# A change to a kernel

A Trainium2 kernel in raw Bass. Each change is traced through the code before it is run; then its result is given, and at the end why.

## The inputs

From the reference program:

~~~python
D_MODEL = 2048
BATCH = 1
SEQ = 256
DEPTH = 1
HEAD_DIM = 128
N_HEADS = D_MODEL // HEAD_DIM
MIX_W = N_HEADS * HEAD_DIM
A_HEADS = 3 * N_HEADS // 8
C_HEADS = N_HEADS // 4
B_HEADS = N_HEADS - A_HEADS - C_HEADS
A_W = A_HEADS * HEAD_DIM
B_W = B_HEADS * HEAD_DIM
C_W = C_HEADS * HEAD_DIM
DIL_PATTERNS = ((128, 1), (512, 4), (2048, 16))
BAND_BLK = 128
NSA_KV = 2
NSA_GROUP = B_HEADS // NSA_KV
KV_W = NSA_KV * HEAD_DIM
CMP_LEN = 32
CMP_STRIDE = 16
SLC_LEN = 64
SLC_TOPN = 8
NSA_WINDOW = 512
FORCE = 1e4
MOBA_BLK = 256
MOBA_TOPK = 3
GATHER_QBLK = 16
REL_BUCKETS = 32
REL_MAX_DIST = 1024
PEER_HEADS = 8
PEER_NKEYS = 128
PEER_EXPERTS = PEER_NKEYS * PEER_NKEYS
PEER_DQ = 256
PEER_TOPK = 16
PEER_TOKBLK = 128
PLE_DIM = 256
EPS = 1e-6
PROJ_SPLITS = (A_W, A_W, A_W, B_W, KV_W, KV_W, KV_W, KV_W, KV_W, KV_W, 3 * B_HEADS, C_W, C_W, C_W)
PROJ_COLS = sum(PROJ_SPLITS)
PROJ_BOUNDS = tuple(int(c) for c in np.cumsum(PROJ_SPLITS)[:-1])
_drawn_inputs = setup_inputs
def setup_inputs(seed: int = 0) -> dict:
    key = jax.random.key(seed)
    k = jax.random.split(key, 20)
    f32 = jnp.float32
    def nrm(kk, shape, scale):
        return jax.random.normal(kk, shape, f32) * scale
    return {
        'x': nrm(k[0], (BATCH, SEQ, D_MODEL), 1.0),
        'p': nrm(k[1], (DEPTH, BATCH, SEQ, PLE_DIM), 1.0),
        'ln_mix': 1.0 + nrm(k[2], (DEPTH, D_MODEL), 0.02),
        'w_in': nrm(k[3], (DEPTH, D_MODEL, PROJ_COLS), D_MODEL ** -0.5),
        'cmp_wk': nrm(k[4], (DEPTH, CMP_LEN, HEAD_DIM, HEAD_DIM), (CMP_LEN * HEAD_DIM) ** -0.5),
        'cmp_wv': nrm(k[5], (DEPTH, CMP_LEN, HEAD_DIM, HEAD_DIM), (CMP_LEN * HEAD_DIM) ** -0.5),
        'cmp_pos': nrm(k[6], (DEPTH, CMP_LEN, HEAD_DIM), 0.1),
        'out_norm': 1.0 + nrm(k[7], (DEPTH, MIX_W), 0.02),
        'w_out': nrm(k[8], (DEPTH, MIX_W, D_MODEL), MIX_W ** -0.5),
        'rel_bias': nrm(k[9], (REL_BUCKETS, N_HEADS), 0.5),
        'ln_ffn': 1.0 + nrm(k[10], (DEPTH, D_MODEL), 0.02),
        'peer_wq': nrm(k[11], (DEPTH, D_MODEL, PEER_HEADS * PEER_DQ), D_MODEL ** -0.5),
        'peer_keys': nrm(k[12], (DEPTH, PEER_HEADS, 2, PEER_NKEYS, PEER_DQ // 2), (PEER_DQ // 2) ** -0.5),
        'peer_u': nrm(k[13], (DEPTH, PEER_EXPERTS, D_MODEL), D_MODEL ** -0.5),
        'peer_v': nrm(k[14], (DEPTH, PEER_EXPERTS, D_MODEL), PEER_HEADS ** -0.5),
        'ln_ple': 1.0 + nrm(k[15], (DEPTH, D_MODEL), 0.02),
        'ple_gate': nrm(k[16], (DEPTH, D_MODEL, D_MODEL), D_MODEL ** -0.5),
        'ple_proj': nrm(k[17], (DEPTH, PLE_DIM, D_MODEL), PLE_DIM ** -0.5),
        'ln_final': 1.0 + nrm(k[18], (D_MODEL,), 0.02),
    }
def setup_inputs(seed=0):
    import zlib
    import numpy as np
    out = dict(_drawn_inputs(seed))
    spreads = {}
    factors = {'out_norm': 2.83, 'ln_ffn': 8.617, 'ln_ple': 64.0, 'ln_final': 8.126}
    for name, (base, spread) in spreads.items():
        noise = np.random.default_rng([zlib.crc32(name.encode()), seed]).standard_normal(out[name].shape)
        drawn = base * np.exp(spread * noise) if base else spread * noise
        out[name] = __import__('jax').numpy.asarray(drawn.astype(out[name].dtype))
    for name, factor in factors.items():
        out[name] = (out[name] * factor).astype(out[name].dtype)
    return out
~~~

## The kernel

This version passes the check below. Parts that the changes do not touch are left out, as marked.

~~~python
import math
import numpy as np
import concourse.bass as bass
from concourse import mybir
SEQ, D, HD = 256, 2048, 128
P = 128
TT = SEQ // P
KT = D // P
A_H, B_H, C_H, KV = 6, 6, 4, 2
NH = A_H + B_H + C_H
GROUP = B_H // KV
GATES = 3 * B_H
# ... lines 13 to 15 left out
PEER_H, NKEYS, TOPK = 8, 128, 16
PLE = 256
BUCKETS, MAX_DIST = 32, 1024
EPS = 1e-6
# ... lines 20 to 27 left out
KCC, VCC = QC + C_H, QC + 2 * C_H
UNITS = VCC + C_H
# ... lines 30 to 35 stand in the diff
QUARTERS = 4
VCOL = D // QUARTERS
# ... lines 38 to 41 left out
TOKB = 4
# ... lines 43 to 71 left out
class Steps:
    def __init__(self, eng, sem):
        self.eng, self.sem, self.n, self.base = eng, sem, 0, 0
    def did(self, ins):
        ins.then_inc(self.sem, 1)
        self.n += 1
    def wait(self):
        self.eng.wait_ge(self.sem, self.base + self.n)
# ... lines 80 to 83 left out
        self.before, self.per_turn = self.n, per_turn
# ... lines 85 to 88 left out
def build(nc, x, p, ln_mix, w_in, cmp_wk, cmp_wv, cmp_pos, out_norm, w_out, rel_bias, ln_ffn, peer_wq,
          peer_keys, peer_u, peer_v, ln_ple, ple_gate, ple_proj, ln_final, table, out):
    fp32, f32r, i32, u32 = mybir.dt.float32, mybir.dt.float32r, mybir.dt.int32, mybir.dt.uint32
    ALU, ACT, AX = mybir.AluOpType, mybir.ActivationFunctionType, mybir.AxisListType
    base = -(-nc.sbuf_base // 64) * 64
    size = {fp32: 4, f32r: 4, i32: 4, u32: 4}
    def at(name, offset, shape, dt=fp32):
        return nc.alloc_sbuf_tensor_at(name, shape, dt, offset=base + offset)
# ... lines 97 to 103 left out
    KB = 1024
    hres = at("hres", 0, [P, TT, D])
# ... lines 106 to 108 left out
    raw = [at(f"raw{r}", (40 + 8 * r) * KB, [P, CHUNK_K, CHUNK_C]) for r in range(RING)]
    whi = [at(f"whi{b}", (72 + 8 * b) * KB, [P, CHUNK_K, CHUNK_C], f32r) for b in range(2)]
    wlo = [at(f"wlo{b}", (88 + 8 * b) * KB, [P, CHUNK_K, CHUNK_C], f32r) for b in range(2)]
# ... lines 112 to 118 left out
    gatest = at("gatest", o_att + 3072, [GATES, SEQ])
    pts = [at(f"pts{b}", o_att + 7680 + b * 1536, [P, RLEN]) for b in range(2)]
    diag = [at(f"diag{b}", o_att + 10752 + b * 1024, [P, TT, P]) for b in range(2)]
    wcmp = [at("wk_cmp", 72 * KB, [P, CMP_LEN, HD]), at("wv_cmp", 120 * KB, [P, CMP_LEN, HD])]
    osq = at("osq", 136 * KB, [P, A_H + C_H, SEQ])
# ... lines 124 to 132 stand in the diff
    ptile = at("ptile", 32 * KB, [P, TT, PLE])
# ... lines 134 to 139 stand in the diff
    hot1 = [[at(f"hot1_{t}_{b}", o_spread[t] + 2 * b * KB, [P, TOKB, NKEYS]) for b in range(HOTS[t])]
            for t in range(TT)]
    hot2 = [[at(f"hot2_{t}_{b}", o_spread[t] + 2 * (HOTS[t] + b) * KB, [P, TOKB, NKEYS]) for b in range(HOTS[t])]
# ... lines 143 to 173 left out
    ident = place("ident", [P, P])
# ... lines 175 to 184 left out
    ssq = place("ssq", [P, TT])
    rstd = place("rstd", [P, TT])
# ... lines 187 to 205 left out
    gaint = place("gaint", [P, 2, KT])
    ssqs = place("ssqs", [P, TT, D // CHUNK_C])
# ... lines 208 to 212 left out
    bank = [banks[:, b, :] for b in range(8)]
# ... lines 214 to 224 left out
    gain_in = sem("gain_in")
    norms = ["mix", "ffn", "ple", "fin"]
    norm_sq = {n: sem(f"{n}_squared") for n in norms[:3]}
    norm_root = {n: sem(f"{n}_root") for n in norms[:3]}
    norm_done = {n: sem(f"{n}_normed") for n in norms}
    tr_done = {n: sem(f"{n}_transposed") for n in norms[:3]}
    tr_hi = {n: sem(f"{n}_xthi") for n in norms[:3]}
    tr_lo = {n: sem(f"{n}_xtlo") for n in norms[:3]}
    stages = ["in", "out", "wq", "gate"]
    landed = [sem(f"weights_landed{r}") for r in range(RING)]
    hi_ready = {s: sem(f"{s}_whi") for s in stages}
    lo_ready = {s: sem(f"{s}_wlo") for s in stages}
# ... lines 237 to 243 stand in the diff
    gate_tr, gate_sb, cmp_tr = sem("gates_transposed"), sem("gates_copied"), sem("cmp_values_transposed")
    xcmp_ready, cmp_mm, cmp_sb = sem("xcmp_ready"), sem("cmp_mm"), sem("cmp_sb")
# ... lines 246 to 250 left out
    kt_mm, kt_sb, sc_mm, sc_sb = sem("keys_transposed"), sem("keys_copied"), sem("key_scores"), sem("key_scores_copied")
    routed, gate_exp = sem("expert_rows"), sem("gate_exp")
    s1_ready, s1_read, chosen, unpacked = sem("step_scores"), sem("step_scores_read"), sem("experts_chosen"), sem("choices_unpacked")
    pick_step, nbest_ready, x_copied = sem("pick_step"), sem("nbest_ready"), sem("x_in_psum")
    fetched = [sem(f"rows_fetched{r}") for r in range(GRING)]
# ... lines 256 to 266 left out
    U_FETCHES = PEER_H * TT * TOPK // GRING
# ... lines 268 to 270 left out
    fin_root, v_final, sums_added = sem("final_root"), sem("v_last_products"), sem("v_sums_added")
    ple_sq, gained, fin_done = sem("ple_squares"), sem("gain_applied"), [sem(f"final_half{h}") for h in range(2)]
# ... lines 273 to 281 stand in the diff
    for c, call in enumerate(CALLS):
        if call[7]:
            HEAD_ORD[call[4]] = len(HEAD_ORD)
    LAST = {c: call[4] for c, call in enumerate(CALLS) if call[8]}
# ... lines 286 to 293 left out
    PAIRS = PEER_STEPS // 2
    HALF = PAIRS // TT
# ... lines 296 to 302 left out
    with block:
        @block.sync
        def _(sp):
            for tt in range(TT):
                sp.dma_start(hres[:, tt, :], x[0, tt * P:(tt + 1) * P, :]).then_inc(x_in, 16)
            sp.dma_start(gain[:, :], ln_mix[0:1, :].partition_broadcast(P)).then_inc(gain_in, 16)
            def stream(stage, ngroups, first_group, gap, after=None):
                w = weights_of(stage)
                cols = ngroups * CHUNK_C
                c0 = first_group * CHUNK_C + gap
                view = w[0, :, c0:c0 + cols].rearrange("(h k q) c -> q h k c", q=P, k=CHUNK_K)
                def turn(i, peeled):
                    for r in range(RING):
                        if not peeled:
                            sp.wait_ge(lo_ready[stage], (first_group // 2 + i) * RING + r - RING + 1)
                        elif after:
                            sp.wait_ge(lo_ready[after], 2 * NG[after] - RING + r + 1)
# ... lines 320 to 323 left out
                        sp.dma_start(raw[r][:, :, :], view[:, half, :, bass.ds(col, CHUNK_C)])\
                            .then_inc(landed[r], 16)
# ... lines 326 to 329 left out
                if stage == "gate":
                    sp.wait_ge(clo_ready, NKEYS)
                    sp.wait_ge(pp_out, 16)
                    sp.dma_start(pp[:, :, :], ppdram).then_inc(pp_in, 16)
# ... lines 334 to 337 left out
            stream("in", QC // 2, 0, 0)
            stream("in", (UNITS - QC) // 2, QC // 2, GATES)
            sp.wait_ge(mm_done["in"], 2 * NG["in"])
            sp.wait_ge(gate_mm, 1)
            for w, sb in ((cmp_wk, wcmp[0]), (cmp_wv, wcmp[1])):
                sp.dma_start(sb[:, :, :], w[0].rearrange("l d e -> d l e")).then_inc(wcmp_in, 16)
            stream("out", NG["out"], 0, 0, after="in")
            sp.wait_ge(s_biased, 2 * NC_)
# ... lines 346 to 354 stand in the diff
            sp.dma_start(ppdram, pp_made[:, :, :]).then_inc(pp_out, 16)
            sp.wait_ge(routed, PEER_STEPS)
            sp.wait_ge(spread_sb[0], SPREADS)
            vview = peer_v[0].rearrange("(c q) d -> q c d", q=P)
            def v_load(c, r):
                sp.dma_start(vraw[r % VRING][:, :], vview[:, bass.ds(c, 1), 0:VBLK * VCOL]
                             .rearrange("q o d -> q (o d)")).then_inc(v_landed[r % VRING], 16)
            for c in range(VBODY):
                if c >= VRING:
                    sp.wait_ge(v_lo_mm, c - VRING + 1)
                v_load(c, c)
            with sp.Fori(1, V_TURNS) as i:
                for r in range(VBODY):
                    sp.wait_ge(v_lo_mm, VBODY * i + r - VRING + 1)
                    v_load(VBODY * i + r, r)
            sp.wait_ge(clo_ready, NKEYS - VRING)
            stream("gate", NG["gate"], 0, 0)
            sp.dma_start(gain[:, :], ln_final[None, :].partition_broadcast(P)).then_inc(gain_in, 16)
            for half in range(2):
                for tt in range(TT):
                    cols = slice(half * D // 2, (half + 1) * D // 2)
                    sp.wait_ge(fin_done[half], (tt + 1) * (half + 1))
                    sp.dma_start(out[0, tt * P:(tt + 1) * P, cols], xn[:, tt, cols]).then_inc(out_sem, 16)
            sp.wait_ge(out_sem, 16 * 2 * TT)
        @block.gpsimd
        def _(pool):
            pool.memset(ident[:, :], 0.0).then_inc(pool_step, 1)
# ... lines 382 to 397 left out
            def split_first_lo(stage):
                pool.wait_ge(hi_ready[stage], 1)
                pool.tensor_tensor(wlo[0][:, :, :], raw[0][:, :, :], whi[0][:, :, :].bitcast(fp32), ALU.subtract)\
                    .then_inc(lo_ready[stage], 1)
# ... lines 402 to 436 left out
            def name_experts(s, b):
# ... lines 438 to 452 left out
                ps.did(pool.tensor_copy(slot_row[:, slots], row4[:, :]))
# ... lines 454 to 456 left out
            def fetch(pairs, peeled, last=False):
                for b in range(2):
                    s = pairs * 2 + b
                    if not peeled and b == 0:
# ... lines 461 to 472 stand in the diff
                            if k == PICK_AT:
                                unpack(s + 1)
                            if k == PICK_AT + 1:
# ... lines 476 to 487 stand in the diff
            ps.leave(PAIRS - 2)
            fetch(PAIRS - 1, False, last=True)
            quarters = peer_v[0].rearrange("e (f c) -> (e f) c", f=QUARTERS)
            def v_fetch(i, half, first=False):
# ... lines 492 to 531 left out
            for g in range(NG["gate"] - 1):
                pool.wait_ge(ple_added, g + 1)
                cols = slice(g * CHUNK_C, (g + 1) * CHUNK_C)
# ... lines 535 to 537 left out
        def _(act):
            def norm_sums(name):
                act.activation(xn[:, 0, :], hres[:, 0, :], ACT.Square, accum_out=ssq[:, 0:1]).then_inc(norm_sq[name], 1)
                act.wait_ge(norm_root[name], 1)
                act.activation(rstd[:, :], ssq[:, :], ACT.Sqrt).then_inc(norm_root[name], 1)
            def take_hi(name):
                for b in range(8):
                    tt, kb = b // 4, b % 4
                    act.wait_ge(tr_done[name], b + 1)
                    act.copy(xthi[:, 4 * kb:4 * kb + 4, tt * P:(tt + 1) * P],
                             bank[2 + b % 4][:, :].rearrange("p (a t) -> p a t", a=4)).then_inc(tr_hi[name], 1)
            def split_hi(stage, turn, r, peeled):
                act.wait_ge(landed[r], 16 * (TURNS_BEFORE[stage] + turn + 1))
                if not (peeled and r < 2):
                    act.wait_ge(mm_done[stage], RING * turn + r - 1)
                act.copy(whi[r % 2][:, :, :], raw[r][:, :, :]).then_inc(hi_ready[stage], 1)
# ... lines 554 to 578 left out
            def copy_to(dst, stage):
                def take(group, parity):
                    act.wait_ge(mm_done[stage], 2 * group + 2)
                    act.copy(dst[:, bass.ds(2 * group, 2), :],
                             bank[parity][:, :].rearrange("p (u t) -> p u t", u=2)).then_inc(evac[stage], 1)
                return take
# ... lines 585 to 594 left out
            def exps(c):
# ... lines 596 to 600 left out
                for tt, cols in ((0, slice(0, w0)), (1, slice(w0, w))):
                    act.activation(pb[c % 3][:, cols], sc[c % 2][:, cols], ACT.Exp, bias=negmax[c % 2][:, tt:tt + 1],
                                   accum_out=zsum[c % 2][:, tt:tt + 1]).then_inc(s_prob, 1)
            def copy_pt(c):
# ... lines 605 to 608 left out
                act.copy(pts[c % 2][0:rows_, 0:w], bank[4 + c % 2][0:rows_, 0:w]).then_inc(s_pts, 1)
            def head_out(c):
                h = LAST[c]
                act.wait_ge(s_pv, c + 1)
                act.copy(ot[:, h, :], bank[6 + HEAD_ORD[h] % 2][:, 0:SEQ]).then_inc(s_ot, 1)
# ... lines 614 to 617 left out
                act.activation(osq[:, n % SIDE, :], ot[:, h, :], ACT.Square).then_inc(g_sq, 1)
            def y_halves(n, a, b):
                g0 = GROUPS[n][0]
                act.wait_ge(y_ready, y_count(n, b))
                act.copy(xthi[:, a:b, :], ysc[n][:, a - g0:b - g0, :]).then_inc(y_hi, 1)
            for s in range(NC_ + 4):
# ... lines 624 to 632 left out
                if s == ROOT_STEP:
                    act.wait_ge(g_root, 2)
                    act.activation(orms[:, 0:2, :], orms[:, 0:2, :], ACT.Sqrt).then_inc(g_rstd, 1)
                for n in range(2):
                    if s == SCALE_STEP[n] + 3:
                        y_halves(n, *GROUPS[n])
            act.wait_ge(g_root, 3)
# ... lines 640 to 655 stand in the diff
                act.mul(nbest[:, :], best[:, 0:1], -1.0).then_inc(nbest_ready, 1)
                act.wait_ge(nbest_ready, s + 1)
                act.activation(gexp[b][:, :], best[:, :], ACT.Exp, bias=nbest[:, :], accum_out=gsum[b][:, :])\
                    .then_inc(gate_exp, 1)
            def step_scores(s, peeled):
                if not peeled:
                    act.wait_ge(s1_read, 4 * s)
                act.copy(s1[:, :, :], scores[:, bass.ds(s, 1), :, :].rearrange("p o c k -> p (o c) k"))\
                    .then_inc(s1_ready, 1)
            def copy_x(tt):
# ... lines 666 to 689 stand in the diff
            for n in range(8):
                act.wait_ge(pp_mm, n + 1)
# ... lines 692 to 698 stand in the diff
                act.copy(spread[:, tt, :, bass.ds(TOKB * q, TOKB)].rearrange("p i t -> p t i"),
                         bank[SPREAD_BANK[m % HOTS[tt]]][:, :].rearrange("p (t i) -> p t i", t=TOKB)).then_inc(spread_sb[tt], 1)
            def tile0_hots(q, m, peeled):
# ... lines 702 to 714 left out
                for a in range(TOKB):
                    act.activation(h[1][:, a, :], h[1][:, a, :], ACT.Copy,
                                   scale=tsl[0][:, 2, bass.ds(TOKB * q + a, 1)]).then_inc(hot_ready, 1)
            def peer(i, spreading, last, first=False):
                for b in range(2):
                    if b == 0 or not last:
                        route_exp(i + b, 1 - b, False)
                    if not last:
                        step_scores(2 * i + b + 2, False)
                    if spreading:
                        q = (2 * (i - HALF) + b) * PER_STEP
                        for m in range(PER_STEP):
                            tile0_hots(q + m, m, first and b == 0)
                            if m >= 1:
# ... lines 729 to 735 stand in the diff
            act.wait_ge(pp_out, 16)
            act.wait_ge(tsl_sb[0], 1)
            peer(HALF, True, False, first=True)
            with act.Fori(HALF + 1, PAIRS - 1) as i:
# ... lines 740 to 742 left out
            act.copy(tsl[1][:, :, :], bank[5][:, 0:3 * P].rearrange("p (a t) -> p a t", a=3)).then_inc(tsl_sb[1], 1)
# ... lines 744 to 747 left out
            def v_halves(i, r, peeled=False):
# ... lines 749 to 756 left out
                act.copy(vhi[r % 2][:, :], vraw[r % VRING][:, :]).then_inc(vhi_ready, 1)
# ... lines 758 to 762 left out
            for tt in range(TT):
                act.wait_ge(v_used, TT * SLOTS - TT + tt + 1)
                act.copy(hres[:, tt, VBLK * VCOL:D], v_sum[tt][:, :]).then_inc(peer_done, 1)
            act.wait_ge(clo_ready, NKEYS)
            for r in range(2):
                split_hi("gate", 0, r, True)
            act.wait_ge(small_sb, 3)
            for n, blk in enumerate(T_BLOCKS):
                for j in range(2):
                    act.wait_ge(tr_done["ple"], 2 * n + j + 1)
                    for u in range(2):
                        k = 4 * blk + 2 * j + u
                        act.activation(xthi[:, k, :], bank[T_BANKS[n % 2][j]][:, u * SEQ:(u + 1) * SEQ], ACT.Copy,
                                       scale=gaint[:, 1, k:k + 1]).then_inc(tr_hi["ple"], 1)
# ... lines 777 to 783 left out
            def group_squares(group):
                cols = bass.ds(group * CHUNK_C, CHUNK_C)
# ... lines 786 to 810 left out
        def _(dve):
# ... lines 812 to 822 left out
            def norm_piece(name, b):
                tt, cols = b // 4, slice(b % 4 * 512, (b % 4 + 1) * 512)
                dve.scalar_tensor_tensor(out=xn[:, tt, cols], in0=hres[:, tt, cols], scalar=rstd[:, tt:tt + 1],
                                         in1=gain[:, cols], op0=ALU.mult, op1=ALU.mult).then_inc(norm_done[name], 1)
# ... lines 827 to 832 left out
            def norm_and_split(name, turn):
                norm_scale(name, turn)
                for b in range(4):
                    norm_piece(name, b)
                for b in range(4):
                    norm_piece(name, 4 + b)
                    take_lo(name, b)
                for b in range(4, 8):
                    take_lo(name, b)
# ... lines 842 to 981 left out
            dve.wait_ge(hi_ready["out"], 1)
            dve.tensor_tensor(wlo[0][:, :, :], raw[0][:, :, :], whi[0][:, :, :].bitcast(fp32), ALU.subtract)\
                .then_inc(lo_ready["out"], 1)
# ... lines 985 to 987 left out
            for m, (a, b) in enumerate(NSA_PARTS):
                y_lo_half(2 + m, 2, a, b)
            def add_mixer(group, parity):
                dve.wait_ge(mm_done["out"], 2 * group + 2)
                cols = bass.ds(group * CHUNK_C, CHUNK_C)
# ... lines 993 to 1001 stand in the diff
                    dve.wait_ge(unpacked, 2 * s)
                dve.nop(nofuse=True)
                for c in range(2):
                    st.did(dve.max(top[:, c, 0:8], s1[:, c, :]))
            def next_keys():
                st.wait_apart()
                for c in range(2):
                    dve.max_index(topi[:, c, 0:8], top[:, c, 0:8], s1[:, c, :]).then_inc(s1_read, 1)
                    dve.match_replace(s2[:, c, :], top[:, c, 0:8], s1[:, c, :], TAKEN).then_inc(s1_read, 1)
            def all_keys(s):
                dve.wait_ge(s1_read, 4 * (s + 1))
                dve.nop(nofuse=True)
                for c in range(2):
                    st.did(dve.max(top[:, c, 8:16], s2[:, c, :]))
            def pairs_of_keys():
                st.wait_apart()
                for c in range(2):
                    st.did(dve.max_index(topi[:, c, 8:16], top[:, c, 8:16], s2[:, c, :]))
                st.did(dve.tensor_tensor(cand[:, :, :], top[:, 0, :, None].broadcast_to([P, TOPK, TOPK]),
                                         top[:, 1, None, :].broadcast_to([P, TOPK, TOPK]), ALU.add))
            c1 = cand[:, :, :].rearrange("p a b -> p (a b)")
            c2 = cand2[:, :, :].rearrange("p a b -> p (a b)")
            def best_pairs(s, peeled):
                st.wait_apart()
                if not peeled:
                    dve.wait_ge(gate_exp, s)
                    dve.nop(nofuse=True)
                st.did(dve.max(best[:, 0:8], c1))
            def next_pairs():
                st.wait_apart()
                st.did(dve.max_index(bestj[:, 0:8], best[:, 0:8], c1))
                st.did(dve.match_replace(c2, best[:, 0:8], c1, TAKEN))
                st.wait_apart()
                st.did(dve.max(best[:, 8:16], c2))
            def all_pairs():
                st.wait_apart()
                st.did(dve.max_index(bestj[:, 8:16], best[:, 8:16], c2))
            def split_pairs(s):
                st.wait()
                dve.tensor_scalar(bidx[:, 0, :], bestj[:, :], 4, None, ALU.logical_shift_right).then_inc(chosen, 1)
                dve.tensor_scalar(bidx[:, 1, :], bestj[:, :], TOPK - 1, None, ALU.bitwise_and).then_inc(chosen, 1)
            ROUTE_STEPS = 2 + 2 + 3 + 1 + 3 + 1
            def tile1_hots(i, m, peeled):
# ... lines 1045 to 1047 left out
                if m % 2:
                    dve.tensor_tensor(hot1[1][m][:, :, :], iota[:, None, :].broadcast_to([P, TOKB, NKEYS]),
                                      tsl[1][:, 0, bass.ds(TOKB * q, TOKB)][:, :, None]
                                      .broadcast_to([P, TOKB, NKEYS]), ALU.is_equal).then_inc(hot2_ready, 1)
                for a in range(TOKB):
                    t = TOKB * q + a
                    dve.tensor_scalar(hot2[1][m][:, a, :], iota[:, :], tsl[1][:, 1, bass.ds(t, 1)],
                                      tsl[1][:, 2, bass.ds(t, 1)], ALU.is_equal, ALU.mult).then_inc(hot2_ready, 1)
            def coefficients(s, b):
                dve.wait_ge(gate_exp, s + 1)
                st.did(dve.reciprocal(gsum[b][:, :], gsum[b][:, :]))
                st.wait()
                dve.wait_ge(gelu_ready, s + 1)
# ... lines 1061 to 1071 stand in the diff
                        coefficients(s - 1, 1 - b)
                    if not last:
                        if k == 0:
                            best_keys(s + 1, False)
                        if k == 1:
                            next_keys()
                            all_keys(s + 1)
                        if k == 2:
                            pairs_of_keys()
                            best_pairs(s + 1, False)
                        if k == 3:
                            next_pairs()
                        if k == 4:
# ... lines 1085 to 1104 stand in the diff
                    peer_step(i, b, 0)
            st.leave(HALF - 1)
            dve.wait_ge(x_copied, TT)
            with dve.Fori(HALF, PAIRS - 1) as i:
                st.enter(i - HALF, 2 * STEP_WORK)
                for b in range(2):
                    peer_step(i, b, 1)
# ... lines 1112 to 1122 left out
            for tt in range(TT):
                dve.tensor_copy(v_sum[tt][:, :], hres[:, tt, VBLK * VCOL:D]).then_inc(v_sums_set, 1)
            dve.wait_ge(v_sums_set, TT)
            def use_v_row(i, r, tt, peeled):
# ... lines 1127 to 1130 left out
                dve.scalar_tensor_tensor(out=v_sum[tt][:, :], in0=vrow[n % VROWS][:, :],
                                         scalar=slot_coef[:, bass.ds(VBODY * i + r + tt * SLOTS, 1)],
                                         in1=v_sum[tt][:, :], op0=ALU.mult, op1=ALU.add).then_inc(v_used, 1)
            def v_lows(i, r, peeled=False):
# ... lines 1135 to 1138 left out
                dve.tensor_tensor(clo[r % 2][:, :, :], spread[:, :, bass.ds(c, 1), :].rearrange("p a o t -> p a (o t)"),
                                  chi[r % 2][:, :, :].bitcast(fp32), ALU.subtract).then_inc(clo_ready, 1)
# ... lines 1141 to 1150 left out
            for n, b in enumerate(reversed(range(VBLK))):
                for tt in range(TT):
                    dve.wait_ge(v_final, TT * n + tt + 1)
                    cols = hres[:, tt, b * VCOL:(b + 1) * VCOL]
# ... lines 1155 to 1215 left out
        def _(pe):
            def transposes(name):
                for b in range(8):
                    tt, kb = b // 4, b % 4
                    pe.wait_ge(norm_done[name], b + 1)
                    if b >= 4:
                        pe.wait_ge(tr_lo[name], b - 3)
                    for a in range(4):
                        k = 4 * kb + a
                        last = pe.transpose(bank[2 + b % 4][:, a * P:(a + 1) * P], xn[:, tt, k * P:(k + 1) * P],
                                            ident[:, :])
                    last.then_inc(tr_done[name], 1)
# ... lines 1228 to 1253 left out
            def run(stage, before_last=None):
                for r in range(RING):
                    chunk(stage, 0, r, True)
                with pe.Fori(1, NG[stage] // 2 - 1) as i:
                    for r in range(RING):
                        chunk(stage, i, r, False)
                if before_last:
                    before_last()
                for r in range(RING):
                    chunk(stage, NG[stage] // 2 - 1, r, False)
# ... lines 1264 to 1329 left out
            def values(c):
# ... lines 1331 to 1338 left out
                if kind == "full":
                    pe.matmul(dst[:, 0:SEQ], pr[:, v, 0:P], pt[:, 0:SEQ], start=first, stop=False,
                              skip_group_check=True)
                    last = pe.matmul(dst[:, P:SEQ], pr[:, v, P:SEQ], pt[:, SEQ:RLEN], start=False, stop=final,
                                     skip_group_check=True)
                else:
                    pe.matmul(dst[:, 0:P], vcm[0:NCMP0, v, :], pt[0:NCMP0, 0:P], start=False, stop=False,
                              skip_group_check=True)
                    last = pe.matmul(dst[:, P:SEQ], vcm[0:NCMP, v, :], pt[0:NCMP, P:SEQ], start=False, stop=final,
                                     skip_group_check=True)
# ... lines 1349 to 1388 left out
                if s >= 1 and s - 5 in LAST and HEAD_ORD[LAST[s - 5]] >= SIDE:
                    add_squares(2, LAST[s - 5])
# ... lines 1391 to 1397 stand in the diff
                    pe.wait_ge(kt_sb, n - 1)
# ... lines 1399 to 1425 stand in the diff
                    last = pe.transpose(bank[2 + k][:, tt * P:(tt + 1) * P], ptile[:, tt, k * P:(k + 1) * P], ident[:, :])
                last.then_inc(pt2_mm, 1)
# ... lines 1428 to 1437 left out
            def transpose_slots(tt):
                pe.wait_ge(coef_ready, (tt + 1) * PEER_H)
                cols = slice(tt * SLOTS, (tt + 1) * SLOTS)
# ... lines 1441 to 1537 left out
~~~

## The check

Each version is built for the chip and then run in the instruction-level simulator with its race detector on. The run must end, and the outputs must be finite and agree with the reference within bounds. A version can fail by a data race, a semaphore race, a deadlock, NaN or inf, wrong values, a read of memory that it has not written, or a refusal by the build. The simulator fills memory that was never written with NaN and refuses most reads of bytes that still belong to an earlier tile. The race detector takes semaphore waits and drains, with what follows from them, as order. Queue order serves between TensorE's matmuls and transposes, except in the row-tile case below; on another engine it does not order a compute instruction's write after an earlier compute instruction's read, whatever the distance. It also counts as data races, when nothing orders them, two engines on one PSUM bank and 32-partition quadrant, reads included; two matmuls from different row tiles of one tiling mode into one bank and quadrant; and two Pool instructions in which different Q7 cores both read or both write the same 16 partitions, the cores being counted from each operand's start partition. A wait on an engine's compute instruction covers its earlier compute instructions. Most reads of SBUF or PSUM bytes last written under another tensor's name are refused, padding included.

## Change 1, to the kernel above

~~~diff
--- before.py
+++ after.py
@@ -30,6 +30,7 @@
 GATE_COL = QC * P
 V_UNITS = [*range(VA, VA + A_H), *range(VS, VS + KV), *range(VW, VW + KV), *range(VCC, VCC + C_H)]
 CHUNK_K, CHUNK_C = 8, 256
+WQ_K = 4
 RING = 4
 GRING = 8
 SLOTS = PEER_H * TOPK
@@ -124,9 +125,15 @@
     orms = at("orms", 146 * KB, [P, 3, SEQ])
     ysc = [at("ysc_dilated", 172 * KB, [P, A_H, SEQ]), at("ysc_moba", 178 * KB, [P, C_H, SEQ]),
            at("ysc_nsa", 150 * KB, [P, B_H, SEQ])]
-    qt = at("qt", 136 * KB, [P, 2 * PEER_H, SEQ])
-    keyst = at("keyst", 152 * KB, [P, 2 * PEER_H, NKEYS])
-    scores = at("scores", 160 * KB, [P, TT * PEER_H, 2, NKEYS])
+    wqraw = [at(f"wqraw{r}", (40 + 4 * r) * KB, [P, WQ_K, CHUNK_C]) for r in range(RING)]
+    wqlo = [at(f"wqlo{r}", (40 + 4 * r) * KB, [P, WQ_K, CHUNK_C], f32r) for r in range(RING)]
+    wqhi = [at(f"wqhi{b}", (56 + 4 * b) * KB, [P, WQ_K, CHUNK_C], f32r) for b in range(2)]
+    xfhi = at("xfhi", 136 * KB, [P, KT, SEQ], f32r)
+    xflo = at("xflo", 152 * KB, [P, KT, SEQ], f32r)
+    fsq = [at(f"fsq{b}", (168 + 2 * b) * KB, [P, TT, CHUNK_C]) for b in range(4)]
+    qt = at("qt", 64 * KB, [P, 4, 2, SEQ])
+    keyst = at("keyst", 190 * KB, [P, 2 * PEER_H, NKEYS])
+    scores = at("scores", 168 * KB, [P, TT * PEER_H, 2, NKEYS])
     keys = at("keys", 176 * KB, [P, 2 * PEER_H, HD])
     pproj = at("pproj", 40 * KB, [P, PLE // P, D])
     pp_made = at("pp_made", 56 * KB, [P, TT, D])
@@ -134,6 +141,7 @@
     ptt = at("ptt", 34 * KB, [P, PLE // P, SEQ])
     spread = at("spread", 32 * KB, [P, TT, NKEYS, P])
     rows = [at(f"rows{r}", (96 + 8 * r) * KB, [P, D]) for r in range(GRING)]
+    early_rows = rows[:5] + [at(f"early_rows{r}", (72 + 8 * (r - 5)) * KB, [P, D]) for r in range(5, GRING)]
     HOTS = [2, 4]
     o_spread = [190 * KB, 160 * KB]
     tsl = [at("tsl0", 198 * KB, [P, 3, P]), at("tsl1", 201 * KB, [P, 3, P])]
@@ -237,7 +245,8 @@
     mm_done = {s: sem(f"{s}_products") for s in stages}
     evac = {s: sem(f"{s}_evacuated") for s in stages}
     NG = {"in": UNITS * P // CHUNK_C, "out": D // CHUNK_C, "wq": D // CHUNK_C, "gate": D // CHUNK_C}
-    TURNS_BEFORE = {s: sum(NG[t] // 2 for t in stages[:n]) for n, s in enumerate(stages)}
+    TURNS = {s: NG[s] // 2 for s in stages} | {"wq": NG["wq"]}
+    TURNS_BEFORE = {s: sum(TURNS[t] for t in stages[:n]) for n, s in enumerate(stages)}
     small_tr, small_sb = sem("small_transposed"), sem("small_copied")
     r_mm, r_sb, r_out, bias_in = sem("r_mm"), sem("r_sb"), sem("r_out"), sem("bias_in")
     gate_hi, gate_lo, gate_mm, gate_sig = sem("gate_hi"), sem("gate_lo"), sem("gate_mm"), sem("gate_sig")
@@ -273,9 +282,6 @@
     T_BLOCKS = (3, 2, 1, 0)
     T_BANKS = [(6, 7), (2, 5)]
     CALLS = calls()
-    SCORE_ORDER = list(enumerate((0, 1, 4, 5, 2, 3, 6, 7)))
-    EARLY_SCORES, LATE_SCORES = SCORE_ORDER[:4], SCORE_ORDER[4:]
-    OVER_QUERIES = (136 - 96) // 8
     NC_ = len(CALLS)
     CMP_STEP, CMP_PARTS = 4, 4
     HEAD_ORD = {}
@@ -346,9 +352,17 @@
             sp.dma_start(gain[:, :], ln_ffn[0:1, :].partition_broadcast(P)).then_inc(gain_in, 16)
             sp.wait_ge(y_lo, 4)
             sp.dma_start(keys[:, :, :], peer_keys[0].rearrange("h c k d -> k (h c) d")).then_inc(keys_in, 16)
-            stream("wq", NG["wq"], 0, 0, after="out")
-            sp.wait_ge(norm_done["ffn"], 4 * TT)
-            sp.wait_ge(lo_ready["wq"], 2 * NG["wq"] - 2)
+            wqview = peer_wq[0].rearrange("(r k q) c -> q r k c", q=P, k=WQ_K)
+            for g in range(NG["wq"]):
+                for r in range(RING):
+                    if g == 0:
+                        sp.wait_ge(lo_ready["out"], 2 * NG["out"] - RING + r + 1)
+                    else:
+                        sp.wait_ge(mm_done["wq"], RING * (g - 1) + r + 1)
+                    sp.dma_start(wqraw[r][:, :, :], wqview[:, r, :, g * CHUNK_C:(g + 1) * CHUNK_C])\
+                        .then_inc(landed[r], 16)
+            sp.wait_ge(norm_done["ffn"], 1 + 4 * TT)
+            sp.wait_ge(mm_done["wq"], RING * NG["wq"])
             sp.dma_start(ptile[:, :, :], p[0, 0].rearrange("(t q) c -> q t c", q=P)).then_inc(p_in, 16)
             sp.dma_start(pproj[:, :, :], ple_proj[0].rearrange("(k q) c -> q k c", q=P)).then_inc(pproj_in, 16)
             sp.wait_ge(pp_sb, 8)
@@ -461,12 +475,11 @@
                         pool.nop(nofuse=True)
                     for k in range(TOPK):
                         slot = k % GRING
-                        if peeled and b == 0 and k == OVER_QUERIES:
-                            pool.wait_ge(sc_mm, 8)
                         if not (peeled and b == 0 and k < GRING):
                             pool.wait_ge(eaten, s * TOPK + k - GRING + 1)
                         pool.nop(nofuse=True)
-                        pool.indirect_dma_start(rows[slot][:, :], None, peer_u[0],
+                        dst = early_rows[slot] if peeled else rows[slot]
+                        pool.indirect_dma_start(dst[:, :], None, peer_u[0],
                                                 bass.IndirectOffsetOnAxis(ap=expert[b][:, k:k + 1], axis=0))\
                             .then_inc(fetched[slot], 16)
                         if b == 0 or not last:
@@ -476,12 +489,12 @@
                                 look_up()
                             if k == PICK_AT + 2:
                                 name_experts(s + 1, 1 - b)
-            split_first_lo("wq")
             unpack(0)
             look_up()
             name_experts(0, 0)
-            pool.wait_ge(mm_done["wq"], 2 * NG["wq"])
+            pool.wait_ge(mm_done["out"], 2 * NG["out"])
             fetch(0, True)
+            pool.wait_ge(mm_done["wq"], RING * NG["wq"])
             with pool.Fori(1, PAIRS - 1) as i:
                 ps.enter(i - 1, 2 * PICK_STEPS)
                 fetch(i, False)
@@ -640,16 +653,58 @@
             act.activation(orms[:, 2, :], orms[:, 2, :], ACT.Sqrt).then_inc(g_rstd, 1)
             for a, b in NSA_PARTS:
                 y_halves(2, a, b)
-            run("out", None, presplit=2)
-            act.wait_ge(mm_done["out"], 2 * NG["out"] - 1)
-            split_hi("wq", 0, 0, True)
-            act.wait_ge(evac["out"], NG["out"])
-            norm_sums("ffn")
-            for n in range(4):
+            def rows_hi(g):
+                act.wait_ge(tr_done["ffn"], g + 1)
+                for u in range(2):
+                    k = 2 * g + u
+                    act.activation(xfhi[:, k, :], bank[2 + g % 2][:, u * SEQ:(u + 1) * SEQ], ACT.Copy,
+                                   scale=gaint[:, 0, k:k + 1]).then_inc(tr_hi["ffn"], 1)
+            def row_squares(g):
+                act.wait_ge(evac["out"], g + 1)
+                if g >= 4:
+                    act.wait_ge(norm_sq["ffn"], TT * (g - 3))
+                cols = slice(g * CHUNK_C, (g + 1) * CHUNK_C)
+                for tt in range(TT):
+                    act.activation(fsq[g % 4][:, tt, :], hres[:, tt, cols], ACT.Square,
+                                   accum_out=ssqs[:, tt, g:g + 1]).then_inc(norm_sq["ffn"], 1)
+            def wq_hi(j):
+                act.wait_ge(landed[j % RING], 16 * (TURNS_BEFORE["wq"] + j // RING + 1))
+                if j == 0:
+                    act.wait_ge(lo_ready["out"], 2 * NG["out"] - 1)
+                if j >= 2:
+                    act.wait_ge(mm_done["wq"], j - 1)
+                act.copy(wqhi[j % 2][:, :, :], wqraw[j % RING][:, :, :]).then_inc(hi_ready["wq"], 1)
+            def take_keys(n):
                 act.wait_ge(kt_mm, n + 1)
                 act.copy(keyst[:, 4 * n:4 * n + 4, :], bank[6 + n % 2][:, :].rearrange("p (a k) -> p a k", a=4))\
                     .then_inc(kt_sb, 1)
-            take_hi("ffn")
+            act.wait_ge(small_sb, 3)
+            for g in range(NG["out"]):
+                for r in range(2):
+                    if g > 0:
+                        split_hi("out", g // 2, 2 * (g % 2) + r, g == 1)
+                if g >= 1:
+                    rows_hi(g - 1)
+                    row_squares(g - 1)
+            wq_hi(0)
+            wq_hi(1)
+            take_keys(0)
+            take_keys(1)
+            rows_hi(NG["out"] - 1)
+            row_squares(NG["out"] - 1)
+            take_keys(2)
+            take_keys(3)
+            def take_queries(g):
+                act.wait_ge(mm_done["wq"], RING * (g + 1))
+                if g >= 4:
+                    act.wait_ge(sc_mm, g - 3)
+                act.copy(qt[:, g % 4, :, :], bank[g % 2][:, :].rearrange("p (u t) -> p u t", u=2)).then_inc(evac["wq"], 1)
+            def take_scores(g):
+                act.wait_ge(sc_mm, g + 1)
+                for tt in range(TT):
+                    act.activation(scores[:, tt * PEER_H + g, :, :],
+                                   bank[2 + g % 2][:, 2 * tt * NKEYS:2 * (tt + 1) * NKEYS].rearrange("p (c k) -> p c k", c=2),
+                                   ACT.Copy, scale=rstd[:, tt:tt + 1]).then_inc(sc_sb, 1)
             def route_exp(turn, b, peeled):
                 s = 2 * turn + b
                 act.wait_ge(chosen, 2 * (s + 1))
@@ -666,24 +721,57 @@
                 act.copy(xps[tt][:, :], xn[:, tt, :]).then_inc(x_copied, 1)
             def copy_first_x():
                 act.wait_ge(kt_sb, 4)
-                act.wait_ge(tr_lo["ffn"], 8)
+                act.wait_ge(norm_done["ffn"], 1 + 4)
                 copy_x(0)
-            def take_scores(order):
-                for j, n in order:
-                    act.wait_ge(sc_mm, j + 1)
-                    act.copy(scores[:, 2 * n:2 * n + 2, :, :],
-                             bank[2 + j % 2][:, :].rearrange("p (s c k) -> p s c k", s=2, c=2)).then_inc(sc_sb, 1)
-            def first_scores():
-                take_scores(EARLY_SCORES)
-                act.wait_ge(sc_sb, 1)
-                step_scores(0, True)
-            run("wq", copy_to(qt, "wq"), presplit=1, beside_first=copy_first_x, beside=first_scores,
-                after_splits=lambda: route_exp(0, 0, True))
-            step_scores(1, False)
-            take_scores(LATE_SCORES)
+            def wq_group(g, middle=None):
+                for r in range(RING):
+                    if g > 0 or r >= 2:
+                        wq_hi(RING * g + r)
+                    if r == 1 and g >= 1:
+                        take_queries(g - 1)
+                    if r == 2 and g >= 1:
+                        take_scores(g - 1)
+                    if middle:
+                        middle(r)
+            def root(r):
+                if r == 1:
+                    act.wait_ge(norm_root["ffn"], 1)
+                    act.activation(rstd[:, :], ssq[:, :], ACT.Sqrt).then_inc(norm_root["ffn"], 1)
+                if r == 3:
+                    act.wait_ge(norm_done["ffn"], 1)
+            def first_step_scores(r):
+                if r == 2:
+                    act.wait_ge(sc_sb, TT)
+                    step_scores(0, True)
+            def first_x(r):
+                if r == 1:
+                    copy_first_x()
+            def first_exp(r):
+                if r == 0:
+                    route_exp(0, 0, True)
+                    act.wait_ge(sc_sb, 2 * TT)
+                    step_scores(1, False)
+            def second_exp(r):
+                if r == 2:
+                    route_exp(0, 1, False)
+                    step_scores(2, False)
+            wq_group(0, root)
+            wq_group(1, first_step_scores)
+            wq_group(2, first_x)
+            wq_group(3, first_exp)
+            wq_group(4)
+            wq_group(5, second_exp)
+            wq_group(6)
+            wq_group(7)
+            take_queries(NG["wq"] - 1)
+            take_scores(NG["wq"] - 1)
             def gelu(turn, b):
                 act.wait_ge(eaten, (2 * turn + b + 1) * TOPK)
                 act.activation(gel[b][:, :], dots[b][:, :], ACT.Gelu).then_inc(gelu_ready, 1)
+            gelu(0, 0)
+            route_exp(1, 0, False)
+            step_scores(3, False)
+            gelu(0, 1)
             for k in range(PLE // P):
                 act.wait_ge(pt2_mm, k + 1)
                 act.copy(ptt[:, k, :], bank[2 + k][:, 0:SEQ]).then_inc(pt2_sb, 1)
@@ -692,7 +780,8 @@
                 tt, cb = n // 4, n % 4
                 act.copy(pp_made[:, tt, cb * 512:(cb + 1) * 512], bank[n % 2][:, :]).then_inc(pp_sb, 1)
             act.wait_ge(pp_sb, 8)
-            act.wait_ge(sc_sb, 8)
+            act.wait_ge(sc_sb, TT * PEER_H)
+            act.wait_ge(norm_done["ffn"], 1 + 4 * TT)
             copy_x(1)
             def take_spread(tt, q, m):
                 act.wait_ge(spread_mm[tt], q + 1)
@@ -729,7 +818,7 @@
                                 take_spread(0, q + m - 1, m - 1)
                         take_spread(0, q + PER_STEP - 1, PER_STEP - 1)
                     gelu(i, b)
-            with act.Fori(0, HALF) as i:
+            with act.Fori(1, HALF) as i:
                 peer(i, False, False)
             act.wait_ge(tsl_mm[0], 1)
             act.copy(tsl[0][:, :, :], bank[5][:, 0:3 * P].rearrange("p (a t) -> p a t", a=3)).then_inc(tsl_sb[0], 1)
@@ -993,9 +1082,32 @@
                 dve.tensor_tensor(hres[:, :, cols], hres[:, :, cols],
                                   bank[parity][:, :].rearrange("p (t c) -> p t c", t=TT), ALU.add)\
                     .then_inc(evac["out"], 1)
-            run("out", add_mixer, first_split=True)
-            dve.wait_ge(evac["out"], NG["out"])
-            norm_and_split("ffn", 1)
+            def out_lo(j):
+                dve.wait_ge(hi_ready["out"], j + 1)
+                dve.tensor_tensor(wlo[j % 2][:, :, :], raw[j % RING][:, :, :], whi[j % 2][:, :, :].bitcast(fp32),
+                                  ALU.subtract).then_inc(lo_ready["out"], 1)
+            def rows_lo(g):
+                dve.wait_ge(tr_hi["ffn"], 2 * (g + 1))
+                for u in range(2):
+                    k = 2 * g + u
+                    dve.scalar_tensor_tensor(out=xflo[:, k, :], in0=bank[2 + g % 2][:, u * SEQ:(u + 1) * SEQ],
+                                             scalar=gaint[:, 0, k:k + 1], in1=xfhi[:, k, :].bitcast(fp32),
+                                             op0=ALU.mult, op1=ALU.subtract).then_inc(tr_lo["ffn"], 1)
+            def wq_lo(j):
+                dve.wait_ge(hi_ready["wq"], j + 1)
+                dve.tensor_tensor(wqlo[j % RING][:, :, :], wqraw[j % RING][:, :, :], wqhi[j % 2][:, :, :].bitcast(fp32),
+                                  ALU.subtract).then_inc(lo_ready["wq"], 1)
+            for g in range(NG["out"]):
+                if g > 0:
+                    out_lo(2 * g)
+                    add_mixer(g - 1, (g - 1) % 2)
+                out_lo(2 * g + 1)
+                if g > 0:
+                    rows_lo(g - 1)
+            wq_lo(0)
+            wq_lo(1)
+            add_mixer(NG["out"] - 1, 1)
+            rows_lo(NG["out"] - 1)
             def best_keys(s, peeled):
                 dve.wait_ge(s1_ready, s + 1)
                 if not peeled:
@@ -1061,11 +1173,11 @@
                 dve.scalar_tensor_tensor(out=slot_coef[:, bass.ds(s * TOPK, TOPK)], in0=gel[b][:, :],
                                          scalar=gsum[b][:, :], in1=gexp[b][:, :], op0=ALU.mult, op1=ALU.mult)\
                     .then_inc(coef_ready, 1)
-            def peer_step(turn, b, tt, first=False, last=False):
+            def peer_step(turn, b, tt, first=False, last=False, ring=rows, beside=None):
                 s = 2 * turn + b
                 for k in range(TOPK):
                     dve.wait_ge(fetched[k % GRING], (s * (TOPK // GRING) + k // GRING + 1) * 16)
-                    r = rows[k % GRING]
+                    r = ring[k % GRING]
                     dve.scalar_tensor_tensor(out=r[:, :], in0=r[:, :], scalar=1.0, in1=xps[tt][:, :], op0=ALU.mult,
                                              op1=ALU.mult, accum_out=dots[b][:, k:k + 1]).then_inc(eaten, 1)
                     if k == 4 and not first:
@@ -1085,20 +1197,41 @@
                             all_pairs()
                         if k == 5:
                             split_pairs(s + 1)
+                    if beside:
+                        beside(k)
             STEP_WORK = ROUTE_STEPS + 1
-            def first_route():
-                best_keys(0, True)
-                next_keys()
-                all_keys(0)
-                pairs_of_keys()
-                best_pairs(0, True)
-                next_pairs()
-                all_pairs()
-                split_pairs(0)
-            run("wq", None, first_split=True, beside=first_route)
+            dve.wait_ge(norm_sq["ffn"], TT * NG["out"])
+            st.did(dve.tensor_reduce(ssq[:, :], ssqs[:, :, :], AX.X, ALU.add))
+            st.wait()
+            dve.tensor_scalar(ssq[:, :], ssq[:, :], 1.0 / D, EPS, ALU.mult, ALU.add).then_inc(norm_root["ffn"], 1)
+            wq_lo(2)
+            dve.wait_ge(norm_root["ffn"], 2)
+            dve.reciprocal(rstd[:, :], rstd[:, :]).then_inc(norm_done["ffn"], 1)
+            wq_lo(3)
+            dve.wait_ge(norm_done["ffn"], 1)
+            dve.wait_ge(gain_in, 32)
+            for tt in range(TT):
+                wq_lo(4 + tt)
+                for b in range(4):
+                    norm_piece("ffn", 4 * tt + b)
+            wq_lo(6)
+            best_keys(0, True)
+            wq_lo(7)
+            next_keys()
+            all_keys(0)
+            wq_lo(8)
+            pairs_of_keys()
+            best_pairs(0, True)
+            wq_lo(9)
+            next_pairs()
+            wq_lo(10)
+            all_pairs()
+            split_pairs(0)
+            for j in range(11, 16):
+                wq_lo(j)
             dve.wait_ge(x_copied, 1)
-            peer_step(0, 0, 0, first=True)
-            peer_step(0, 1, 0)
+            peer_step(0, 0, 0, first=True, ring=early_rows, beside=lambda k: wq_lo(16 + k))
+            peer_step(0, 1, 0, ring=early_rows)
             with dve.Fori(1, HALF) as i:
                 st.enter(i - 1, 2 * STEP_WORK)
                 for b in range(2):
@@ -1391,7 +1524,21 @@
             add_squares(2, LAST[NC_ - 1])
             pe.wait_ge(y_lo, 4)
             pe.wait_ge(cmp_sb, 5)
-            run("out")
+            def transpose_rows(g):
+                pe.wait_ge(evac["out"], g + 1)
+                if g >= 2:
+                    pe.wait_ge(tr_lo["ffn"], 2 * (g - 1))
+                for u in range(2):
+                    k = 2 * g + u
+                    for tt in range(TT):
+                        last = pe.transpose(bank[2 + g % 2][:, u * SEQ + tt * P:u * SEQ + (tt + 1) * P],
+                                            hres[:, tt, k * P:(k + 1) * P], ident[:, :])
+                last.then_inc(tr_done["ffn"], 1)
+            for g in range(NG["out"]):
+                chunk("out", g // 2, 2 * (g % 2), g < 2)
+                if g >= 1:
+                    transpose_rows(g - 1)
+                chunk("out", g // 2, 2 * (g % 2) + 1, g < 2)
             pe.wait_ge(keys_in, 16)
             for n in range(4):
                 if n >= 2:
@@ -1399,27 +1546,43 @@
                 for a in range(4):
                     last = pe.transpose(bank[6 + n % 2][:, a * P:(a + 1) * P], keys[:, 4 * n + a, :], ident[:, :])
                 last.then_inc(kt_mm, 1)
-            transposes("ffn")
-            pe.wait_ge(tr_lo["ffn"], 8)
-            pe.wait_ge(evac["out"], NG["out"])
-            def key_scores(order):
-                for j, n in order:
-                    tt, h0 = n // 4, 2 * (n % 4)
-                    if j >= 2:
-                        pe.wait_ge(sc_sb, j - 1)
-                    for a in range(4):
-                        hc = 2 * h0 + a
-                        last = pe.matmul(bank[2 + j % 2][:, a * P:(a + 1) * P], qt[:, hc, tt * P:(tt + 1) * P],
-                                         keyst[:, hc, :], start=True, stop=True)
-                    last.then_inc(sc_mm, 1)
-            def early_scores():
-                pe.wait_ge(kt_sb, 4)
-                pe.wait_ge(evac["wq"], 4)
-                key_scores(EARLY_SCORES)
-            run("wq", before_last=early_scores)
-            pe.wait_ge(evac["wq"], NG["wq"])
-            key_scores(LATE_SCORES)
-            pe.wait_ge(sc_sb, 8)
+                if n == 1:
+                    transpose_rows(NG["out"] - 1)
+            def key_scores(g):
+                pe.wait_ge(evac["wq"], g + 1)
+                if g == 0:
+                    pe.wait_ge(kt_sb, 4)
+                if g >= 2:
+                    pe.wait_ge(sc_sb, TT * (g - 1))
+                for tt in range(TT):
+                    for c in range(2):
+                        last = pe.matmul(bank[2 + g % 2][:, (2 * tt + c) * NKEYS:(2 * tt + c + 1) * NKEYS],
+                                         qt[:, g % 4, c, tt * P:(tt + 1) * P], keyst[:, 2 * g + c, :],
+                                         start=True, stop=True)
+                last.then_inc(sc_mm, 1)
+            for g in range(NG["wq"]):
+                acc = bank[g % 2]
+                for r in range(RING):
+                    pe.wait_ge(lo_ready["wq"], RING * g + r + 1)
+                    if g == 0:
+                        pe.wait_ge(tr_lo["ffn"], WQ_K * (r + 1))
+                    if g == 0 and r == 0:
+                        pe.wait_ge(evac["out"], NG["out"])
+                    if g >= 2 and r == 0:
+                        pe.wait_ge(evac["wq"], g - 1)
+                    for k in range(WQ_K):
+                        kk = WQ_K * r + k
+                        for u in range(2):
+                            cols = slice(u * P, (u + 1) * P)
+                            hi, lo = wqhi[r % 2][:, k, cols], wqlo[r][:, k, cols]
+                            for n, (a, b) in enumerate([(hi, xfhi[:, kk, :]), (hi, xflo[:, kk, :]), (lo, xfhi[:, kk, :])]):
+                                last = pe.matmul(acc[:, u * SEQ:(u + 1) * SEQ], a, b, start=kk == 0 and u == 0 and n == 0,
+                                                 stop=kk == KT - 1 and n == 2, skip_group_check=True)
+                    last.then_inc(mm_done["wq"], 1)
+                    if r == 0 and g >= 1:
+                        key_scores(g - 1)
+            key_scores(NG["wq"] - 1)
+            pe.wait_ge(sc_sb, TT * PEER_H)
             pe.wait_ge(p_in, 16)
             for k in range(PLE // P):
                 for tt in range(TT):
~~~

### Trace

1. Hunks in order.
- `WQ_K = 4`: new constant.
- Memory map (KB): wqraw/wqlo 40–56 (same bytes), wqhi 56–64, qt 64–72 (four slots), xfhi 136–152, xflo 152–168, fsq 168–176, scores 168–184, keyst 190–198.
- `early_rows`: rows 0–4 plus three at 72–96.
- `TURNS`: wq counts 8 turns in `landed`.
- Score-order constants removed.
- SP: hand-written wq loads; later waits on `mm_done["wq"]` 32 and `norm_done["ffn"]` 9.
- Pool: first fetch goes to early_rows after `mm_done["out"]`; `split_first_lo("wq")` removed.
- ACT: transposed residual into xfhi, squares into fsq/ssqs, wq high parts, queries, scaled scores, step-0/1 routing pulled forward; loop starts at 1.
- DVE: out lows, mixer, xflo, wq lows, norm, first route, steps with `ring` and `beside`.
- PE: row transposes in banks 2/3, key transposes in 6/7, wq in 0/1, scores in 2/3.

2. Weight ring. Do the loads overwrite live raw data? For g=0 the waits are 13, 14, 15, 16 on `lo_ready["out"]`. wqraw 0 and 1 lie in raw[0], whose last chunk is 12 (count 13); 2 and 3 lie in raw[1], chunk 13 (count 14). For g>=1 the wait is `RING * (g - 1) + r + 1`, so chunk (g-1, r) has been multiplied. wqhi covers raw[2], last read by chunk 14; ACT waits `2 * NG["out"] - 1` = 15. That DVE read itself waited for ACT's read. Closed.

3. The in-place low. `wqlo[j % RING]` replaces `wqraw[j % RING]` at identical addresses, element for element. ACT reads wqraw before `hi_ready`, DVE reads it next, PE reads under the name wqlo, and the next DMA writes wqraw before it is read again. wqhi has two slots: `wq_hi(j)` waits `mm_done["wq"]` j-1, which is chunk j-2. Names and order hold. Landed count: wq turn g waits 16*(before+g+1); gate adds 8 turns, matching eight loads per slot.

4. The `out` loop. g=0: two highs were presplit and low 0 is made by the line before; DVE makes low 1. g=1: ACT splits chunks 2 and 3 on mm_done 1 and 2; DVE makes low 2, adds group 0 at mm_done 2, makes low 3; PE runs chunk 2, transposes at evac 1, runs chunk 3. ACT `rows_hi(0)` follows tr_done 1, DVE `rows_lo(0)` follows tr_hi 2. g=7 ends with chunk 15. wlo[j%2] is safe because hi j already waited for chunk j-2. No cycle.

5. Tail of `out`. DVE does wq_lo(0), wq_lo(1), then add_mixer(7). These need ACT's `wq_hi(0)`, `wq_hi(1)`, which precede the key copies. PE transposes key blocks 0 and 1, then `transpose_rows(7)` at evac 8 and tr_lo 12. ACT takes keys 0 and 1, then rows_hi(7). PE's block 2 waits kt_sb 1. All are reached.

6. PSUM banks. Do ACT and DVE meet in bank 2/3? rows_lo waits `2 * (g + 1)`, both ACT reads; the next rows_hi uses the other bank; transposes two groups later wait `tr_lo` 2(g-1). key_scores(0) and (1) reuse these banks after PE waited tr_lo 16 at g=0, r=3; from g=2 `sc_sb` TT*(g-1) frees the bank. Banks 0/1: evac out 8, then evac wq g-1. `copy_first_x` still waits kt_sb 4 for banks 6/7. The xps alias line is left out; its former waits cover banks 2–7, while bank 0/1 were wq accumulators beside it. Early scores used 2/3 around the same time, which agrees with xps[0] in 4–7.

7. Accumulation. `start=kk == 0 and u == 0 and n == 0` clears the bank's bits once. The u=1 half then meets clear bits and overwrites, as the Trainium skill's PSUM page states; later products add. Score matmuls each start and finish alone. Shapes are 128x128 by 128x256, and `(r k q)` gives row kk*128+q, matching xfhi[:, kk].

8. Norm chain. norm_sq reaches 16, DVE reduces ssqs [P,2,8] to [P,2] with `st.wait()`, raises norm_root to 1, ACT Sqrt makes 2, DVE reciprocal makes norm_done 1. DVE waits for its own increment before norm_piece; ACT waits it at r=3, before any `scale=rstd`. hres read after add_mixer on DVE is ordered through ACT's evac wait behind norm_sq. fsq reuse waits norm_sq; scores over fsq follows norm_root 1.

9. Scores on ACT. step_scores(0) waits sc_sb 2, (1) waits 4. Is step_scores(2) ordered after take_scores(2)? It has no direct sc_sb wait beyond 4. It follows take_scores(4), which waits sc_mm 5; PE's key_scores(4) waited `TT * (g - 1)` = 6, so take_scores(2) is complete. step_scores(3) follows sc_mm 8, which implies 12. Scores over keys (176–184): take_keys(3) waited kt_mm 4. qt slot reuse waits sc_mm g-3.

10. Deadlock in the interleave.
- Group 3, r=0: wq_hi(12) needs chunk 10, hence wq_lo(10), issued before split_pairs(0). ACT then waits chosen 2, met; step_scores(1) waits s1_read 4, met. DVE's wq_lo(13) follows.
- peer_step(0,0): best_keys(1) at k=0 needs s1_ready 2, met in group 3; wq_lo(16) follows.
- Group 5, r=2: wq_hi(22) needs chunk 20, i.e. k=4's low; chosen 4 comes at k=5, before wq_lo(21).
- k=15 gives wq_lo(31). SP's g=7 load waits chunk 24+r, from k=8 on. Pool refills follow eaten.
- peer_step(0,1), k=4 needs gelu_ready 1; ACT issues `gelu(0, 0)` before route_exp(1,0), whose chosen 6 follows at k=5, so gexp[0] is rewritten after coefficients read it.
No cycle.

11. Fetch buffers. early_rows 5–7 cover whi and wlo[0], rows 0–4 cover 96–136; PE's reads end at mm_done out 16, which Pool waits. Both b of the first pair use early_rows on Pool and DVE alike. The loop's rows 5–7 cover xfhi and xflo; Pool waits mm_done wq 32 first. Rows 0–4 rely on eaten.

12. Later regions. ptile waits norm_done 9 for the gain bytes; pproj waits mm_done 32; pp_made over qt and wqhi comes after ACT met sc_mm 8 and mm_done 32. keyst shares 190–198 with tile 0's hot tiles, written much later, so routing scratch that lives with them cannot lie there. Whether other scratch lies at 176–184 is in left-out lines.

13. The gain. `gaint[:, 0, k:k + 1]` is multiplied into xfhi and xflo; gaint[:, 1] is the ple gain. Whether row 0 holds ln_ffn is decided by left-out lines; the small_sb wait of 3 is the one the ple reader uses. The printed lines do not contradict it, though no printed reader needed ln_ffn transposed before. rstd applied per token on score partitions is algebraically right.

14. Weighing. No printed line shows a race, a cycle or a stale read. The riskiest new access is step_scores(2), closed by key_scores(4)'s sc_sb 6 through sc_mm 5. What remains is gaint row 0 (wrong values) and unseen neighbours of scores. The forecast is a pass.

Verdict before the run: it passes the check (chance of passing: 69 in 100).

### Result

The version passed the check. It also gave the right result on a Trainium2 chip.

## Why change 1 passed

A near version failed with a semaphore race:

~~~text
SemaphoreRace: SP (I-384) increments semaphore 130:weights_landed1 from 256 to 272 and is not ordered after Activation (I-2270)'s wait for it >= 256, which can be met by SP (I-358) (incremented it to 256) and also by this update: on hardware the wait may pass after either.
~~~

From that version to this one:

~~~diff
--- before.py
+++ after.py
@@ -357,5 +357,5 @@
                 for r in range(RING):
                     if g == 0:
-                        sp.wait_ge(lo_ready["out"], 2 * NG["out"] - RING + r // 2 + 1)
+                        sp.wait_ge(lo_ready["out"], 2 * NG["out"] - RING + r + 1)
                     else:
                         sp.wait_ge(mm_done["wq"], RING * (g - 1) + r + 1)
~~~

The tight place is the first wq load into each slot of the ring. By bytes, `wqraw[0]` and `wqraw[1]` both lie in `raw[0]`, last read by chunk 12, so a count of 13 would be enough; slots 2 and 3 lie in `raw[1]`, chunk 13, count 14. The near version's `r // 2 + 1` gives exactly 13, 13, 14, 14.

Each load also raises `landed[r]`, on which ACT waits in `split_hi` for chunk 12 + r. For r=1 a count of 13 proves only chunk 12's low part done. The first wq load could therefore raise `weights_landed1` from 256 to 272 while ACT's wait for >= 256, met by chunk 13's load, had not been passed. That is the message's pair.

`r + 1` gives 13, 14, 15, 16. Low part 13 needs `hi_ready["out"]` 14, which comes after ACT's wait, so the increment is ordered behind it. Later turns keep this with `RING * (g - 1) + r + 1` on `mm_done["wq"]`. The deciding rule: an increment that a `>=` wait did not count, but that can meet it in place of one that it counted, must be ordered after that wait or after the increments that it counted; in the near version it was ordered after neither.

The trace in hindsight. The forecast was right. Step 2 decided it: its counts 13, 14, 15, 16 and its raw-slot overlaps recount correctly, but it tested them against bytes, never asking whether a new `landed` increment is ordered after ACT's last wait. A false phrase, step 3: "gate adds 8 turns"; wq adds the 8, as `NG["wq"]`, and gate itself has 4. Steps 6 (xps banks), 12 (scratch at 176–184) and 13 (row 0 of `gaint`) rested on left-out lines; the correct result in the simulator and on the chip settles the gain row's values, and the clean check finds no bank conflict or scratch overlap.

To carry over. When a DMA ring is re-cut into smaller slots over old buffers but keeps its semaphores, check each first load twice: against the last reader of the bytes, and against the last wait on the semaphore it increments, or the increments which that wait counted.
